# A change to a kernel

A Trainium2 kernel in raw Bass. Each change is traced through the code before it is run; then its result is given, and at the end why.

## The inputs

From the reference program:

~~~python
D_MODEL = 2048
BATCH = 1
SEQ = 512
DEPTH = 1
DEC_BATCH = 8
DEC_SEQ = 1
PAST_LEN = 512
PAGE_SIZE = 128
ATTN_WIDTH = D_MODEL // 2
POOL_WIDTH = D_MODEL - ATTN_WIDTH
N_HEADS = 8
HEAD_DIM = ATTN_WIDTH // N_HEADS // 2
N_QK_HEADS = 2 * N_HEADS
V_DIM = 2 * HEAD_DIM
POOL_WINDOWS = (2, 4, 8, 16)
N_POOL_GROUPS = len(POOL_WINDOWS)
POOL_GROUP = POOL_WIDTH // N_POOL_GROUPS
POOL_STATE = max(POOL_WINDOWS) - 1
PROJ_WIDTH = 3 * ATTN_WIDTH + POOL_WIDTH
D_FF = -(-(8 * D_MODEL) // (3 * 256)) * 256
PLE_DIM = 256
ROPE_THETA = 10000.0
Q_BLOCK = 128
EPS = 1e-6
kernel_name = "hybrid_diffattn_multiscale_pool_decoder_step"
_drawn_inputs = setup_inputs
def setup_inputs(seed: int = 0) -> dict:
    key = jax.random.key(seed)
    ks = jax.random.split(key, 32)
    f = jnp.float32
    n_pages = PAST_LEN // PAGE_SIZE
    n_used = DEC_BATCH * n_pages
    n_pool = n_used + n_used // 4
    nrm = lambda i, shape, s: jax.random.normal(ks[i], shape, f) * s
    page_table = jax.random.permutation(ks[7], n_pool)[:n_used].reshape(DEC_BATCH, n_pages).astype(jnp.int32)
    return {
        "x_prompt": nrm(0, (BATCH, SEQ, D_MODEL), 1.0),
        "x_sample": nrm(1, (DEC_BATCH, DEC_SEQ, D_MODEL), 1.0),
        "p_prompt": nrm(2, (DEPTH, BATCH, SEQ, PLE_DIM), 1.0),
        "p_sample": nrm(3, (DEPTH, DEC_BATCH, DEC_SEQ, PLE_DIM), 1.0),
        "cache_k": nrm(4, (DEPTH, n_pool, PAGE_SIZE, N_QK_HEADS, HEAD_DIM), 1.0),
        "cache_v": nrm(5, (DEPTH, n_pool, PAGE_SIZE, N_HEADS, V_DIM), 1.0),
        "state_pool": nrm(6, (DEPTH, DEC_BATCH, POOL_STATE, POOL_WIDTH), 1.0),
        "page_table": page_table,
        "g_mix": 1.0 + nrm(8, (DEPTH, D_MODEL), 0.02),
        "w_in": nrm(9, (DEPTH, D_MODEL, PROJ_WIDTH), D_MODEL ** -0.5),
        "w_out": nrm(10, (DEPTH, D_MODEL, D_MODEL), D_MODEL ** -0.5),
        "lambda_q1": nrm(11, (DEPTH, HEAD_DIM), 0.1),
        "lambda_k1": nrm(12, (DEPTH, HEAD_DIM), 0.1),
        "lambda_q2": nrm(13, (DEPTH, HEAD_DIM), 0.1),
        "lambda_k2": nrm(14, (DEPTH, HEAD_DIM), 0.1),
        "g_sub": 1.0 + nrm(15, (DEPTH, V_DIM), 0.02),
        "w_pool": nrm(16, (DEPTH, N_POOL_GROUPS, POOL_GROUP, POOL_GROUP), POOL_GROUP ** -0.5),
        "pool_scale": 1.0 + nrm(17, (DEPTH, POOL_WIDTH), 0.02),
        "g_ffn": 1.0 + nrm(18, (DEPTH, D_MODEL), 0.02),
        "w_gate_up": nrm(19, (DEPTH, D_MODEL, 2 * D_FF), D_MODEL ** -0.5),
        "w_down": nrm(20, (DEPTH, D_FF, D_MODEL), D_FF ** -0.5),
        "g_ple": 1.0 + nrm(21, (DEPTH, D_MODEL), 0.02),
        "w_ple_gate": nrm(22, (DEPTH, D_MODEL, D_MODEL), D_MODEL ** -0.5),
        "w_ple_proj": nrm(23, (DEPTH, PLE_DIM, D_MODEL), PLE_DIM ** -0.5),
        "g_final": 1.0 + nrm(24, (D_MODEL,), 0.02),
    }
def setup_inputs(seed=0):
    import zlib
    import numpy as np
    out = dict(_drawn_inputs(seed))
    spreads = {}
    factors = {'g_mix': 2.839,
     'lambda_k2': 3.322,
     'g_sub': 6.166,
     'pool_scale': 5.886,
     'g_ffn': 4.995,
     'g_ple': 8.0,
     'g_final': 2.827}
    for name, (base, spread) in spreads.items():
        noise = np.random.default_rng([zlib.crc32(name.encode()), seed]).standard_normal(out[name].shape)
        drawn = base * np.exp(spread * noise) if base else spread * noise
        out[name] = __import__('jax').numpy.asarray(drawn.astype(out[name].dtype))
    for name, factor in factors.items():
        out[name] = (out[name] * factor).astype(out[name].dtype)
    return out
~~~

## The kernel

This version passes the check below. Parts that the changes do not touch are left out, as marked.

~~~python
from contextlib import ExitStack
import numpy as np
import concourse.bass as bass
from concourse import mybir
ALU = mybir.AluOpType
ACT = mybir.ActivationFunctionType
AX = mybir.AxisListType
F32 = mybir.dt.float32
F32R = mybir.dt.float32r
I32 = mybir.dt.int32
ds = bass.ds
P = 128
D = 2048
SEQ = 512
NB = 8
T = SEQ + NB
HT = T // 2
KD = D // P
NH = 8
HD = 64
AW = NH * P
PW = D - AW
PT = PW // P
WINDOWS = (2, 4, 8, 16)
PS = max(WINDOWS) - 1
# ... lines 26 to 29 left out
NPG = PAST // PAGE
EPS = 1e-6
LAM0 = 0.8 - 0.6
SCALE = HD ** -0.5
BIG = 1e30
SL = 16 * P
# ... lines 36 to 62 left out
C_ID, C_MASK, C_ONE, C_INV = 0, 128, 256, 384
C_WIN = C_INV + PT * 16
C_SEL = C_WIN + PT * 4
C_PAIR = C_SEL + len(WINDOWS) * NB
C_SGN = C_PAIR + NH
C_EPS = C_SGN + 2
C_TURN = C_EPS + 1
PER_HEAD = 2 * NPG
TURN_N = P + PER_HEAD * (NH - 1)
C_ALL = C_TURN + TURN_N
# ... lines 73 to 78 stand in the diff
    return NH + 3 * h + 1
def u_slab(h):
    return NH + 3 * h + 2
def turn(i):
    return i + 2 * sum(i >= u_slab(g) for g in (2, 4, 6))
def pool_turn(t):
    return turn(u_slab(2 * (t // 2 + 1))) - 2 + t % 2
# ... lines 86 to 120 left out
class Slab:
    def __init__(self, number, half=0):
        self.index = number + 2 * half
        self.slot = number % 2
        self.home = 2 if isinstance(number, int) and number == 2 else self.slot
        self.turn = number // 2 + half + (RAW_SLABS if number >= PLE_N else 0)
class Steps:
    def __init__(self, eng, sem):
        self.eng, self.sem, self.base, self.k, self.last = eng, sem, 0, 0, None
    def step(self, ins):
        self.k += 1
        ins.then_inc(self.sem, 1)
        self.last = (self.sem, self.base + self.k)
    def says(self, ins, sem, value):
        ins.then_inc(sem, 1)
        self.last = (sem, value)
    def wait(self):
        self.eng.wait_ge(*self.last)
# ... lines 139 to 154 left out
def layer(nc, x_prompt, x_sample, p_prompt, p_sample, cache_k, cache_v, state_pool, page_table,
# ... lines 156 to 171 left out
    with ExitStack() as ctx:
        def sb(name, shape, dt=F32, where=ctx):
            return where.enter_context(nc.sbuf_tensor(name, shape, dt))
# ... lines 175 to 178 left out
        raw = [sb(f"raw{i}", [P, SL]) for i in range(2)]
        wh = [sb(f"w_high{i}", [P, SL], F32R) for i in range(2)]
        wl = [sb(f"w_low{i}", [P, SL], F32R) for i in range(2)]
# ... lines 182 to 185 left out
        rstd = sb("rstd", [P, T])
        sums = sb("sums", [P, 3 * (T + 16) + T])
        C = sb("constants", [P, C_TURN])
        gains = sb("gains", [P, V_ALL])
# ... lines 190 to 196 left out
        keys = sb("key_pages", [P, NPG, AW])
        with ExitStack() as mixing:
            region = sb("region", [P, KD * T], where=mixing)
# ... lines 200 to 211 left out
        ident = C[:, C_ID:C_ID + P]
        ones = C[:, C_ONE:C_ONE + P]
        eps = C[:, C_EPS:C_EPS + 1]
        sum_sq = sums[:, 0:T]
        sq = [sums[:, (2 + i) * T:(3 + i) * T] for i in range(2)]
        cos_r, sin_r = q_now[:, :], nat[:, :]
        u_row = [sums[:, i * (T + 16):(i + 1) * (T + 16)] for i in range(3)]
# ... lines 219 to 226 stand in the diff
        w_row = late[:, 6144:6656]
        w_turn = [late[:, 6656:7168], small[:, 0:512]]
        e_row = late[0:16, 7168:7168 + PAST]
        by_head = late[:, KD * T - TURN_N:KD * T]
        state = region[0:NB * PS, 0:PW]
        nat_k, nat_v, nat_u = (keys[:, i, :] for i in range(3))
        def part(start, n):
            return small[:, start:start + n]
        k_new = part(512, 64).rearrange("p (h b) -> p h b", h=NH)
        v_new = part(576, 64).rearrange("p (h b) -> p h b", h=NH)
        q_new = part(640, 64).rearrange("p (h b) -> p h b", h=NH)
        u_new = part(704, NH * 23).rearrange("p (h b) -> p h b", h=NH)
        prod_new = part(888, 128)
        s_new = small[0:16, 1016:1024]
        o_past = part(1024, 128)
        state_sum = part(1152, 64)
# ... lines 243 to 257 left out
        gsub = part(1366, 1)
        v_squares = part(1368, 128)
        w_past = part(1368, 128)
        x_ss = part(1368, 16).rearrange("p (c b) -> p c b", c=4)
        x_sum = part(1384, 5)
        x_inv = part(1389, 5)
        x_diag = sums[:, 512:512 + SEQ]
        xs_diag = sums[0:NB, 1024:1024 + NB]
# ... lines 266 to 309 left out
        vec_nat = k_now[0:V_ALL, 0:P]
        lam_in = small[0:1, 0:4 * HD].rearrange("p (a d) -> p a d", a=4)
        lam_pr = small[0:1, 256:256 + 2 * HD].rearrange("p (a d) -> p a d", a=2)
        lam_s = small[0:1, 400:402]
        lam_e = small[0:1, 402:404]
        lam_d = small[0:1, 404:405]
        acc = [ps(f"acc{i}", [P, 2, 512]) for i in range(2)]
        sc = ps("scores", [P, 2, 512])
        mbank = ps("mail_bank", [P, 512])
        obank = ps("o_bank", [P, 512])
# ... lines 320 to 322 left out
        fin_sums = [acc[0][:, 0, 320:321], acc[0][:, 0, 321:322], acc[1][:, 0, 320:321], sc[:, 0, 320:321],
# ... lines 324 to 326 left out
        bank_y = [acc[0][:, 1, 0:HT], acc[1][:, 1, 0:HT]]
        bank_z = [sc[:, 0, 0:HT], sc[:, 1, 0:HT]]
        names = """
            t_scaled t_summed t_high t_low t4_high t4_low out_read part_high part_low sum_done prod_done copied joined cell_sums cell_high cell_low h_saved added first_high first_low rest_high rest_low
            w_low_done o_high_done o_low_done onew_low setup_landed gains_landed rope_landed x_turned state_landed misc_stored
# ... lines 332 to 342 stand in the diff
            new_taken pool_step""".split()
        S = {n: sem(n) for n in names}
        raw_landed = [sem(f"raw_landed{i}") for i in range(2)]
        x_landed = [sem(f"x_landed{i}") for i in range(4)]
        odd_landed = [sem(f"raw_odd_landed{i}") for i in range(2)]
# ... lines 348 to 363 left out
        def src_in(c):
            return w_in_v[:, :, c * P:(c + 1) * P]
        @block.sync
        def _(sp):
            def load(slab, src, first=False):
                if not first:
                    sp.wait_ge(S["w_low_done"], slab.index - 1)
                k = src.shape[1]
                sp.dma_start(raw[slab.slot][:, :].rearrange("p (k n) -> p k n", k=k), src)\
                    .then_inc(raw_landed[slab.slot], 16)
            def load_pages(b, pages, source, landed, free=()):
                numbers = [sp.value_load(pt_sb[0:1, ds(b * NPG + g, 1)], min_val=0,
                                         max_val=cache_k.shape[1] - 1) for g in range(NPG)]
                if free:
                    sp.wait_ge(*free)
                for g, page in enumerate(numbers):
# ... lines 380 to 395 stand in the diff
            load(Slab(3), src_in(3))
            sp.wait_ge(S["x_turned"], 8)
            sp.wait_ge(S["x_squared"], 9)
            sp.dma_start(region[0:NB * PS, 2048:2048 + PW], state_pool[0].rearrange("b s n -> (b s) n"))\
                .then_inc(S["state_landed"], 16)
            sp.dma_start(pool_sample[0, :, 0:PS - 1, :], state_pool[0, :, 1:PS, :])\
                .then_inc(S["misc_stored"], 16)
            sp.dma_start(pt_sb[:, :], page_table.rearrange("b n -> (b n)").rearrange("(a n) -> a n", a=1))\
                .then_inc(S["pt_landed"], 16)
            sp.wait_ge(S["pt_landed"], 16)
            for h in range(4, NH):
                load(Slab(h), src_in(h))
            def load_k(h):
                load(Slab(k_slab(h)), src_in(NH + h))
            def load_v(h):
                load(Slab(v_slab(h)), src_in(2 * NH + h))
# ... lines 412 to 423 left out
            sp.dma_start(by_head, const[:, C_TURN:C_ALL]).then_inc(S["pt_landed"], 16)
# ... lines 425 to 461 left out
            sp.wait_ge(S["pooled_low"], PT)
# ... lines 463 to 467 left out
            def store_act(t, low):
                sp.wait_ge(S["cell_low"], low)
# ... lines 470 to 579 left out
        def _(pe):
            def mm(o, l, r, start=True, stop=True):
                return pe.matmul(o, l, r, start=start, stop=stop)
# ... lines 583 to 588 left out
            def begin(slab, t, first=False):
                pe.wait_ge(S["w_low_done"], slab.index + 1)
                if not first:
                    pe.wait_ge(S["acc_free"], t - 1)
            def part_of(slab, pair, t, ks, waits=None):
                for k in ks:
                    if waits:
                        waits(k)
                    ins = product(pair, wh[slab.home][:, k * P:(k + 1) * P],
                                  wl[slab.home][:, k * P:(k + 1) * P],
                                  xh[:, k, :], xl[:, k, :], k == 0, k == KD - 1)
                    if k == KD - 1:
                        ins.then_inc(S["acc_ready"], 1)
                return ins
            def whole(slab, pair, t, waits=None, first=False):
                begin(slab, t, first)
                part_of(slab, pair, t, range(KD), waits)
            def stats(phase):
                pe.wait_ge(S["pool_summed"], KD * phase)
                squares = sum_sq_ple if phase == 2 else sum_sq
                for a in (0, 1):
                    bank = sc[:, a, 0:HT] if phase == 2 else (mbank, obank)[a][:, 0:HT]
                    ins = mm(bank, ones, squares[:, a * HT:(a + 1) * HT])
                ins.then_inc(S["stats_ready"], 1)
            pe.wait_ge(S["setup_landed"], 32)
# ... lines 614 to 621 stand in the diff
                if k >= 2:
# ... lines 623 to 643 stand in the diff
                pe.wait_ge(S["gains_ready"], 1)
                for b in range(4):
                    mm(mbank[:, b * P:(b + 1) * P], ones, x_diag[:, b * P:(b + 1) * P])
                mm(obank[:, 0:NB], ones[0:NB, :], xs_diag).then_inc(S["x_spread"], 1)
            def sum_state():
                pe.wait_ge(S["state_landed"], 16)
                pe.wait_ge(S["x_copied"], KD)
                for t in range(PT):
                    g = t * len(WINDOWS) // PT
                    ins = mm(sc[:, 0, t * NB:(t + 1) * NB], region[0:NB * PS, 2048 + t * P:2048 + (t + 1) * P],
                             C[0:NB * PS, C_SEL + g * NB:C_SEL + (g + 1) * NB])
# ... lines 655 to 681 stand in the diff
            def k_natural(h):
                pe.wait_ge(S["rotated"], NH + h + 1)
                mail_turn("k", h)
                for b in range(4):
                    ins = pe.transpose(mbank[:, b * P:(b + 1) * P], k_home(h)[:, b * P:(b + 1) * P], ident)
# ... lines 687 to 693 left out
            def scores(g, b):
                if b == 0:
                    pe.wait_ge(S["rotated"], NH + g + 1)
# ... lines 697 to 711 left out
            def values(g, b):
                pe.wait_ge(S["mail_free"], MAIL[f"t{b}", g] + 1)
# ... lines 714 to 739 left out
            def own_values(g):
                pe.wait_ge(S["mail_free"], MAIL["pv1", g] + 1)
# ... lines 742 to 1015 left out
            def turn_p():
                pe.wait_ge(S["p_landed"], 32)
                for k in (0, 1):
                    bank = (mbank, obank)[k]
                    for b in range(4):
                        pe.transpose(bank[:, b * P:(b + 1) * P], p_nat[:, b, k * P:(k + 1) * P], ident)
                    ins = pe.transpose(sc[:, 0, SC_P + k * NB:SC_P + (k + 1) * NB], ps_nat[:, k * P:(k + 1) * P], ident[0:NB, 0:NB])
                ins.then_inc(S["p_turned"], 1)
            def first_two():
                def tile(s, n):
                    k = X_ORDER[n]
                    if s == 0:
                        pe.wait_ge(S["x_low"], 2 * KD + n + 1)
                    col = slice(place_of(k) * P, (place_of(k) + 1) * P)
                    ins = product(acc[s], wh[s][:, col], wl[s][:, col], xh[:, k, :], xl[:, k, :], n == 0, n == KD - 1)
# ... lines 1031 to 1046 stand in the diff
                pe.wait_ge(S["w_low_done"], PLE_N + 1)
                tile(0, HK)
                pe.wait_ge(S["w_low_done"], PLE_N + 2)
                tile(1, HK)
                for n in range(HK + 1, KD):
                    if n == HK + 4:
                        pe.wait_ge(S["root_ready"], 2)
# ... lines 1054 to 1070 left out
            def project(j, s):
# ... lines 1072 to 1074 left out
                if s > 0 or not is_first(j):
                    pe.wait_ge(S["proj_free"], m)
# ... lines 1077 to 1080 left out
                ins.then_inc(S["proj_ready"], 1)
            def turn_y(m, s):
                pe.wait_ge(S["hg_ready"], m + 1)
                if not is_first(m):
                    pe.wait_ge(S["y_taken"], m)
                for b in range(4):
                    pe.transpose(mbank[:, b * P:(b + 1) * P], hg_row[s][:, b * P:(b + 1) * P], ident)
                pe.transpose(obank[0:NB, 0:P], hg_row[s][:, SEQ:T], ident).then_inc(S["y_turned"], 1)
# ... lines 1089 to 1097 left out
            pe.wait_ge(S["p_low"], 2)
            pe.wait_ge(S["root_ready"], 2)
# ... lines 1100 to 1124 left out
            def half_projection(i):
# ... lines 1126 to 1133 left out
                ins.then_inc(S["proj_ready"], 1)
            def half_turn(i):
                s, a, tokens, n = quarter(i)
                pe.wait_ge(S["hg_ready"], KD - 2 + i + 1)
                pe.wait_ge(S["y_taken"], KD - 2 + i)
# ... lines 1139 to 1142 left out
                ins.then_inc(S["y_turned"], 1)
# ... lines 1144 to 1149 left out
            for i in range(4):
# ... lines 1151 to 1158 left out
                if i == 2:
                    pe.wait_ge(S["pool_summed"], KD * 2 + KD)
                    row_sums(sum_sq, (0, 1), True, True).then_inc(S["fin_stats"], 1)
# ... lines 1162 to 1168 left out
            row_sums(sq[1], (2, 3, 4), False, True).then_inc(S["fin_stats"], 1)
        @block.scalar
        def _(act):
            A = Steps(act, S["act_step"])
            def high(slab, n=KD):
                act.wait_ge(raw_landed[slab.slot], 16 * (slab.turn + 1))
                act.activation(wh[slab.home][:, 0:n * P], raw[slab.slot][:, 0:n * P], ACT.Copy).then_inc(S["w_high_done"], 1)
            def square(phase, m, slot, number=None):
# ... lines 1177 to 1179 left out
                row = h_all[:, ds(m, 1), :].rearrange("p a t -> p (a t)")
                if phase == 2:
                    act.activation(sq_ple[slot], halves(row), ACT.Square).then_inc(S["squared"], 1)
                else:
                    act.activation(sq[slot], row, ACT.Square).then_inc(S["squared"], 1)
            def x_high(k, gain):
                act.activation(xh[:, k, :], h_all[:, k, :], ACT.Copy,
                               scale=gains[:, gain + k:gain + k + 1]).then_inc(S["x_high"], 1)
            def root(phase):
                act.wait_ge(S["stats_ready"], phase)
                if phase == 2:
                    act.activation(halves(rstd[:, :]), sc_t, ACT.Sqrt, scale=1.0 / D, bias=eps).then_inc(S["root_ready"], 1)
                else:
                    for a in (0, 1):
                        ins = act.activation(rstd[:, a * HT:(a + 1) * HT], (mbank, obank)[a][:, 0:HT], ACT.Sqrt,
                                             scale=1.0 / D, bias=eps)
                    ins.then_inc(S["root_ready"], 1)
            for v, at, n in ((g_mix[0], V_MIX, 16), (g_ffn[0], V_FFN, 16), (g_ple[0], V_PLE, 16),
                             (g_final, V_FINAL, 16), (pool_scale[0], V_POOL, 8), (g_sub[0], V_SUB, 1)):
                act.dma_start(vec_nat[at:at + n, :], v.rearrange("(k p) -> k p", p=P))\
                    .then_inc(S["gains_landed"], 16)
            for i, v in enumerate((lq1, lk1, lq2, lk2)):
# ... lines 1202 to 1226 stand in the diff
                    act.wait_ge(S["rotated"], n)
                for q in range(4):
                    o = q + 1 - 2 * (q % 2)
                    ins = act.activation(halves(v_now[32 * q:32 * q + 32, :]), acc[t % 2][32 * o:32 * o + 32, :, 0:HT], ACT.Copy)
                ins.then_inc(S["swapped"], 1)
            def high_in(i):
                act.wait_ge(S["acc_ready"], turn(i - 2) + 1)
# ... lines 1234 to 1241 stand in the diff
            act.activation(qb[0:NB, 512:1024], sc[0:NB, 1, :], ACT.Copy).then_inc(S["q_copied"], 1)
            act.wait_ge(S["q_copied"], 2)
            act.dma_start(q_rows, qb[0:NB, :]).then_inc(S["q_stored"], 16)
            def swap_k(h):
                if h:
                    act.wait_ge(S["mail_ready"], MAIL["v", h - 1] + 1)
                swap(NH + h, turn(k_slab(h)))
# ... lines 1249 to 1253 left out
            def exps(g, b):
# ... lines 1255 to 1258 left out
                for c in (0, 1):
                    ins = act.activation(probs[:, c, 0:n], sc[:, c, 0:n], ACT.Exp, bias=top[:, c:c + 1],
                                         scale=-1.0, accum_out=esum[:, 4 * c + b:4 * c + b + 1])
# ... lines 1262 to 1267 left out
            def store_v(g):
                act.wait_ge(S["mail_free"], MAIL["v", g] + 1)
# ... lines 1270 to 1278 left out
            def sample_exp(g):
# ... lines 1280 to 1282 left out
                act.activation(e_row, mbank[0:16, :], ACT.Exp, bias=min_past[:, g:g + 1], scale=-1.0,
                               accum_out=sum_past[:, g:g + 1]).then_inc(S["mail_free"], 1)
            def square_o(g):
                act.wait_ge(S["o_ready"], 4 * g + 4)
                act.wait_ge(S["e_inv_ready"], g + 1)
                for b in range(4):
                    ins = act.activation(probs[:, 0, b * P:(b + 1) * P], obank[:, b * P:(b + 1) * P], ACT.Square,
                                         scale=e_inv[:, b:b + 1], accum_out=o_ss[:, b:b + 1])
                A.step(ins)
                A.wait()
                act.activation(o_root, o_ss, ACT.Sqrt, scale=1.0 / P, bias=eps).then_inc(S["o_squared"], 1)
# ... lines 1294 to 1341 left out
            def mixed_high(t, pair):
                act.wait_ge(S["mixed_ready"], t - MIXED + 1)
                act.activation(halves(xh[:, NH + t, :]), pair[:, :, 0:HT], ACT.Copy,
                               scale=gains[:, V_POOL + t:V_POOL + t + 1]).then_inc(S["pooled_high"], 1)
# ... lines 1346 to 1399 left out
            def t_scale(k, *which):
                if 2 <= k < HK - 1:
                    act.wait_ge(S["t_low"], 3 * (k - 1))
                for a in which:
                    tile = k + HK * a
                    act.activation(b_rows(k)[a], h_all[:, tile, :], ACT.Copy,
                                   scale=gains[:, V_FFN + tile:V_FFN + tile + 1]).then_inc(S["t_scaled"], 1)
# ... lines 1407 to 1413 left out
            def x_high_half(k):
                act.wait_ge(S["out_read"], k + 1)
                act.activation(xh[:, k, 0:HT], h_all[:, k, 0:HT], ACT.Copy,
                               scale=gains[:, V_FFN + k:V_FFN + k + 1]).then_inc(S["x_high"], 1)
# ... lines 1418 to 1586 left out
            def ple(j, more=True):
                for s in (0, 1):
# ... lines 1589 to 1595 left out
                    act.activation(hg_row[s], h_all[:, ds(m, 1), :].rearrange("p a t -> p (a t)"), ACT.Copy,
                                   scale=gains[:, ds(m + V_FINAL, 1)]).then_inc(S["hg_ready"], 1)
# ... lines 1598 to 1602 left out
                    act.wait_ge(S["y_turned"], m + 1)
                    act.activation(ys_nat[:, ds(m * P, P)], obank[0:NB, 0:P], ACT.Copy)
                    act.activation(h_all[:, ds(m, 1), 0:SEQ], mbank[:, :].rearrange("p (a n) -> p a n", a=1),
                                   ACT.Copy).then_inc(S["y_taken"], 1)
            with act.Fori(0, KD // 2 - 1) as j:
                ple(j)
            def half_column(i):
# ... lines 1610 to 1620 left out
                act.activation(hg_row[s][:, tokens], tile, ACT.Copy,
                               scale=gains[:, m + V_FINAL:m + V_FINAL + 1]).then_inc(S["hg_ready"], 1)
                act.activation(sq[s][:, tokens], tile, ACT.Square).then_inc(S["squared"], 1)
# ... lines 1624 to 1628 left out
                act.wait_ge(S["y_turned"], done)
                if a:
                    act.activation(ys_nat[:, m * P:(m + 1) * P], obank[0:NB, 0:P], ACT.Copy)
                act.activation(h_all[:, m, a * 2 * P:(a + 1) * 2 * P], mbank[:, a * 2 * P:(a + 1) * 2 * P],
                               ACT.Copy).then_inc(S["y_taken"], 1)
            def finish_root(a):
                act.wait_ge(S["fin_stats"], a + 1)
                for b in ((0, 1), (2, 3, 4))[a]:
                    n = NB if b == 4 else P
                    act.activation(fin[0:n, b:b + 1], fin_sums[b], ACT.Sqrt, scale=1.0 / D,
                                   bias=eps[0:n, :]).then_inc(S["fin_root"], 1)
                if not a:
                    act.activation(fin[:, 6:7], eps, ACT.Sigmoid)
            def finish(a):
                act.wait_ge(S["fin_inv"], 2 * a + 1)
                act.wait_ge(S["y_taken"], KD + 2 * a)
                if a:
                    act.wait_ge(S["w_low_done"], Slab(PLE_N + KD - 1).index + 1)
# ... lines 1647 to 1655 left out
        def _(dve):
            V = Steps(dve, S["dve_step"])
            tt, stt, ts = dve.tensor_tensor, dve.scalar_tensor_tensor, dve.tensor_scalar
            def low(slab, n=KD):
                dve.wait_ge(S["w_high_done"], slab.index + 1)
                tt(wl[slab.home][:, 0:n * P], raw[slab.slot][:, 0:n * P], wh[slab.home][:, 0:n * P].bitcast(F32),
                   ALU.subtract).then_inc(S["w_low_done"], 1)
            def x_low(k, src, scalar, base):
                dve.wait_ge(S["x_high"], base + k + 1)
                if scalar is None:
                    ins = tt(xl[:, k, :], src, xh[:, k, :].bitcast(F32), ALU.subtract)
                else:
                    ins = stt(out=xl[:, k, :], in0=src, scalar=scalar, in1=xh[:, k, :].bitcast(F32),
                              op0=ALU.mult, op1=ALU.subtract)
                ins.then_inc(S["x_low"], 1)
            def norm_split(phase, gain, base, k):
                x_low(k, h_all[:, k, :], gains[:, gain + k:gain + k + 1], base)
# ... lines 1673 to 1730 stand in the diff
                    V.step(ts(sgnlam, C[0:16, C_SGN + 1:C_SGN + 2], neglam[0:16, :], C[0:16, C_SGN:C_SGN + 1], ALU.mult, ALU.add))
            V.wait()
            dve.tensor_copy(q_new, q_all[:, :, SEQ:T]).then_inc(S["new_taken"], 1)
            V.step(ts(cos_r, cos_r, -1.0 / SCALE, None, ALU.mult))
            V.step(ts(sin_r, sin_r, -1.0 / SCALE, None, ALU.mult))
# ... lines 1736 to 1744 left out
            def soften(g, b):
# ... lines 1746 to 1750 left out
                dve.tensor_reduce(top, sc[:, :, 0:n + P], AX.X, ALU.min).then_inc(S["maxed"], 1)
# ... lines 1752 to 1769 left out
            def take_v(h):
# ... lines 1771 to 1774 left out
                dve.tensor_copy(v_new[:, h, :], v_now[:, SEQ:T]).then_inc(S["v_ready"], 1)
            def take_u(h):
# ... lines 1777 to 1780 left out
                dve.tensor_copy(u_new[:, h, :], u_row[0][:, 16 + SEQ - PS:16 + T]).then_inc(S["u_taken"], 1)
            def pool_u(h):
# ... lines 1783 to 1796 left out
                stt(out=dest[:, 16:T], in0=a[:, 32:536], scalar=1.0 / win, in1=u[:, 32:536], op0=ALU.mult,
                    op1=ALU.subtract).then_inc(S["u_taken"], 1)
            def sum_pages(g):
                dve.wait_ge(S["mail_ready"], MAIL["x", g] + 1)
                dve.tensor_reduce(o_past[:, g * 16:(g + 1) * 16], mbank[:, 0:PER_HEAD * NH].rearrange("p (r n) -> p r n", n=NPG),
                                  AX.X, ALU.add).then_inc(S["mail_free"], 1)
# ... lines 1803 to 1896 left out
                V.says(dve.tensor_copy(s_new, mbank[0:16, 0:NB]), S["mail_free"], MAIL["new", NH - 1] + 1)
# ... lines 1898 to 1975 left out
                tt(tile, pair[:, :, 0:HT], tile, ALU.add).then_inc(S["acc_free"], 1)
# ... lines 1977 to 2146 left out
            def entry():
                raw11, raw12, raw21, raw22 = raws(0)
                k, b2 = HK - 1, b_rows(HK - 1)[1]
                dve.wait_ge(raw_landed[1], 16 * (BASE + 1))
# ... lines 2151 to 2188 left out
            def landings_of(n, odd):
                return (0 if odd else BASE) + NS // 2 + 2 * ((n - NS) // 2 + 1)
            def ple_row(n):
                k = X_ORDER[n]
                dve.wait_ge(S["x_high"], 2 * KD + n + 1)
# ... lines 2194 to 2200 stand in the diff
                dve.wait_ge(S[high], count)
                tt(quarter_of(wl[s], False, a), quarter_of(raw[s], False, a), quarter_of(wh[s], False, a).bitcast(F32),
                   ALU.subtract).then_inc(S[signal], 1)
            for v in range(ND):
                n, q = NS + v, len(resident(v // 4)[1])
# ... lines 2206 to 2237 left out
            def wp_low(j):
                dve.wait_ge(S["wp_high"], j + 1)
                tt(act_l[:, 2, 0:512], wp_raw, act_h[:, 2, 0:512].bitcast(F32), ALU.subtract).then_inc(S["wp_low"], 1)
            dve.wait_ge(S["p_turned"], 1)
            dve.tensor_copy(p_turn[:, :, SEQ:T], sc[:, 0, SC_P:SC_P + 2 * NB].rearrange("p (k b) -> p k b", k=2)).then_inc(S["p_copied"], 1)
            for k, bank in enumerate((mbank, obank)):
                dve.tensor_copy(p_turn[:, k, 0:SEQ], bank[:, :]).then_inc(S["p_copied"], 1)
            for k in (0, 1):
                dve.wait_ge(S["p_high"], k + 1)
                tt(act_l[:, k, :], p_turn[:, k, :], act_h[:, k, :].bitcast(F32), ALU.subtract).then_inc(S["p_low"], 1)
            wp_low(0)
            def ple(j, more=True):
                for s in (0, 1):
# ... lines 2251 to 2254 left out
                    dve.wait_ge(S["proj_ready"], m + 1)
# ... lines 2256 to 2352 left out
~~~

## The check

Each version is built for the chip and then run in the instruction-level simulator with its race detector on. The run must end, and the outputs must be finite and agree with the reference within bounds. A version can fail by a data race, a semaphore race, a deadlock, NaN or inf, wrong values, a read of memory that it has not written, or a refusal by the build. The simulator fills memory that was never written with NaN and refuses most reads of bytes that still belong to an earlier tile.

## Change 1, to the kernel above

~~~diff
--- before.py
+++ after.py
@@ -73,6 +73,9 @@
 V_MIX, V_FFN, V_PLE, V_FINAL, V_POOL, V_SUB = 0, 16, 32, 48, 64, 72
 V_ALL = 73
 LEAD = 6
+OPEN = 4
+EARLY_QUARTERS = 2
+SECOND_ROWS = (5, 7, 9, 11, 12, 13, 15)
 def k_slab(h):
     return NH + 3 * h
 def v_slab(h):
@@ -219,8 +222,8 @@
         q_all = region[:, 0:NH * T].rearrange("p (h t) -> p h t", h=NH)
         k_all = region[:, NH * T:2 * NH * T].rearrange("p (h t) -> p h t", h=NH)
         h_all = late.rearrange("p (k t) -> p k t", k=KD)
-        x_nat = [region[:, i * 2048:(i + 1) * 2048].rearrange("p (b n) -> p b n", b=4) for i in range(3)]
-        xs_nat = region[0:NB, 3 * 2048:3 * 2048 + D]
+        x_nat = [region[:, i * 2048:(i + 1) * 2048].rearrange("p (b n) -> p b n", b=4) for i in range(4)]
+        xs_nat = keys[0:NB, 0:2, :].rearrange("p g n -> p (g n)")
         pages_v = late[:, 0:NPG * AW].rearrange("p (g n) -> p g n", g=NPG)
         qb = late[:, 4096:5120]
         probs = late[:, 5120:6144].rearrange("p (c k) -> p c k", c=2)
@@ -332,11 +335,11 @@
             h_spilled x_low dotted mail_ready naturals_stored
             pooled_low p_landed wp_landed p_copied wp_low nat_stored v_stored y_stored acc_free
             acc_ready pool_summed stats_ready setup_turned x_copied gains_ready
-            state_summed state_ready lam_ready neglam_summed rotated mail_free root_ready
+            state_summed rest_landed lam_ready neglam_summed rotated mail_free root_ready
             lam_landed pt_landed x_squared x_summed x_rooted x_diagonal x_spread x_read mix_landed mixed_ready exped scored q_stored qb_landed combined o_scaled o_ready
             new_products q_turned q_copied e_inv_ready s_minned deltas deltas_exped coefs w_past_clear
             neglam_ready naturals u_taken onew_squared onew_scaled onew_high naturals_copied
-            p_turned act_low_done proj_free proj_ready hg_ready y_taken y_turned p_low fin_stats
+            p_turned quarter_landed proj_free proj_ready hg_ready y_taken y_turned p_low fin_stats
             act_step w_high_done x_high lam_summed lam_exped swapped maxed multiplied v_ready
             o_squared pooled_high silued act_product
             act_high_done wp_high p_high h_done squared fin_root fin_inv y_scaled dve_step
@@ -380,16 +383,16 @@
                     sp.dma_start(pages[:, g, :], source[ds(page, 1), :, :].rearrange("a t n -> t (a n)"))\
                         .then_inc(landed[g], 16)
             xp = x_prompt[0].rearrange("(b p) n -> p b n", p=P)
-            sp.dma_start(C[:, :], const[:, 0:C_TURN]).then_inc(S["setup_landed"], 16)
+            sp.dma_start(C[:, 0:P], const[:, 0:P]).then_inc(S["setup_landed"], 16)
             sp.dma_start(xs_nat, x_sample.rearrange("b s n -> (b s) n")).then_inc(S["setup_landed"], 16)
             sp.dma_start(x_nat[0], xp[:, :, 0:512]).then_inc(x_landed[0], 16)
-            load(Slab(0), src_in(0), first=True)
-            sp.dma_start(x_nat[1], xp[:, :, 512:1024]).then_inc(x_landed[1], 16)
+            first = raw[0][:, :].rearrange("p (k n) -> p k n", k=KD)
+            sp.dma_start(first[:, 0:OPEN, :], src_in(0)[:, 0:OPEN, :]).then_inc(S["quarter_landed"], 16)
+            sp.dma_start(first[:, OPEN:KD, :], src_in(0)[:, OPEN:KD, :]).then_inc(raw_landed[0], 16)
             load(Slab(1), src_in(1), first=True)
-            sp.dma_start(x_nat[2], xp[:, :, 1024:1536]).then_inc(x_landed[2], 16)
-            sp.wait_ge(S["x_turned"], 4)
-            sp.wait_ge(S["x_squared"], 5)
-            sp.dma_start(x_nat[0], xp[:, :, 1536:2048]).then_inc(x_landed[3], 16)
+            for c in (1, 2, 3):
+                sp.dma_start(x_nat[c], xp[:, :, c * 512:(c + 1) * 512]).then_inc(x_landed[c], 16)
+            sp.dma_start(C[:, P:C_TURN], const[:, P:C_TURN]).then_inc(S["rest_landed"], 16)
             load(Slab(2), src_in(2))
             sp.dma_start(q_now[:, :], rope[:, 0, :]).then_inc(S["rope_landed"], 16)
             sp.dma_start(nat[:, :], rope[:, 1, :]).then_inc(S["rope_landed"], 16)
@@ -614,8 +617,9 @@
             for k in range(KD):
                 ins = pe.transpose(mbank[:, k * NB:(k + 1) * NB], xs_nat[:, k * P:(k + 1) * P], ident[0:NB, 0:NB])
             ins.then_inc(S["setup_turned"], 1)
-            pe.wait_ge(S["gains_landed"], 16 * 6)
-            pe.transpose(obank[:, 0:V_ALL], vec_nat, ident[0:V_ALL, 0:V_ALL]).then_inc(S["setup_turned"], 1)
+            def turn_gains():
+                pe.wait_ge(S["gains_landed"], 16 * 6)
+                pe.transpose(obank[:, 0:V_ALL], vec_nat, ident[0:V_ALL, 0:V_ALL]).then_inc(S["setup_turned"], 1)
             def turn_x(k):
                 if k % 4 == 0:
                     pe.wait_ge(x_landed[k // 4], 16)
@@ -623,21 +627,23 @@
                     pe.wait_ge(S["x_copied"], k - 1)
                 for b in range(4):
                     ins = pe.transpose(sc[:, k % 2, b * P:(b + 1) * P],
-                                       x_nat[k // 4 % 3][:, b, k % 4 * P:(k % 4 + 1) * P], ident)
+                                       x_nat[k // 4][:, b, k % 4 * P:(k % 4 + 1) * P], ident)
                 ins.then_inc(S["x_turned"], 1)
             def x_waits(base):
                 return lambda k: pe.wait_ge(S["x_low"], base + k + 1)
             def dense(i, n):
                 slab = Slab(i)
                 if n == 0:
-                    begin(slab, turn(i), i < 2)
-                ins = part_of(slab, acc[turn(i) % 2], turn(i), (2 * n, 2 * n + 1), x_waits(0) if i < 2 else None)
+                    begin(slab, turn(i))
+                ins = part_of(slab, acc[turn(i) % 2], turn(i), (2 * n, 2 * n + 1))
                 if i == u_slab(NH - 1) and n == KD // 4 - 1:
                     ins.then_inc(S["x_read"], 1)
             def row(i, k):
                 slab = Slab(i)
                 if k == 0:
-                    begin(slab, i, True)
+                    pe.wait_ge(S["first_low"], i + 1)
+                elif k == OPEN:
+                    pe.wait_ge(S["w_low_done"], i + 1)
                 part_of(slab, acc[i], i, (k,), x_waits(0))
             def spread_rstd():
                 pe.wait_ge(S["x_diagonal"], 5)
@@ -655,27 +661,31 @@
                 ins.then_inc(S["state_summed"], 1)
                 pe.wait_ge(S["lam_ready"], 1)
                 mm(sc[:, 1, 0:1], ones[0:1, :], lam_d).then_inc(S["neglam_summed"], 1)
-            for k in range(4):
+            turn_x(0)
+            turn_gains()
+            for k in range(1, OPEN):
                 turn_x(k)
-            for k in range(4, KD):
-                turn_x(k)
-                row(0, k - 4)
-                if k >= 12:
-                    row(1, 2 * k - 24)
-                    row(1, 2 * k - 23)
-            for k in range(12, KD):
+            for i in (0, 1):
+                for k in range(OPEN):
+                    row(i, k)
+            turn_x(OPEN)
+            turn_x(OPEN + 1)
+            second = iter(range(OPEN, KD))
+            for k in range(OPEN, KD):
+                if k + 2 < KD:
+                    turn_x(k + 2)
                 row(0, k)
-                if k < 14:
-                    row(1, k - 4)
-            for k in range(10, 14):
+                if k in SECOND_ROWS:
+                    row(1, next(second))
+            for k in second:
                 row(1, k)
-            spread_rstd()
-            row(1, 14)
-            row(1, 15)
-            sum_state()
             for h in range(2, NH):
                 for n in range(KD // 2):
                     dense(h, n)
+                    if h == 2 and n == 5:
+                        spread_rstd()
+                if h == 3:
+                    sum_state()
             def mail_turn(name, g):
                 if MAIL[name, g]:
                     pe.wait_ge(S["mail_free"], MAIL[name, g])
@@ -1031,16 +1041,16 @@
                     if n == KD - 1:
                         ins.then_inc(S["acc_ready"], 1)
                 pe.wait_ge(S["added"], 6 * (ND - 1))
-                pe.wait_ge(S["first_low"], 1)
+                pe.wait_ge(S["first_low"], EARLY_QUARTERS + 1)
                 tile(0, 0)
                 tile(0, 1)
                 pe.wait_ge(S["added"], 6 * ND)
-                pe.wait_ge(S["first_low"], 2)
+                pe.wait_ge(S["first_low"], EARLY_QUARTERS + 2)
                 tile(1, 0)
                 tile(1, 1)
                 for n in range(2, HK):
                     if n == 4:
-                        pe.wait_ge(S["first_low"], 4)
+                        pe.wait_ge(S["first_low"], EARLY_QUARTERS + 4)
                     tile(0, n)
                     tile(1, n)
                 stats(2)
@@ -1202,25 +1212,45 @@
                 act.dma_start(lam_in[:, i, :], v).then_inc(S["lam_landed"], 16)
             act.wait_ge(S["setup_landed"], 32)
             act.activation(sums[0:NB, 0:D], xs_nat, ACT.Square, accum_out=x_sum[0:NB, 4:5]).then_inc(S["x_squared"], 1)
-            act.wait_ge(S["lam_summed"], 1)
-            act.activation(lam_e, lam_s, ACT.Exp).then_inc(S["lam_exped"], 1)
-            act.wait_ge(S["gains_ready"], 1)
-            act.wait_ge(S["x_squared"], 1)
-            act.activation(x_inv[0:NB, 4:5], x_sum[0:NB, 4:5], ACT.Sqrt, scale=1.0 / D,
-                           bias=eps[0:NB, :]).then_inc(S["x_rooted"], 1)
-            for k in range(KD):
+            def open_high(i, first):
+                part = slice(0, OPEN * P) if first else slice(OPEN * P, SL)
+                act.activation(wh[i][:, part], raw[i][:, part], ACT.Copy)\
+                    .then_inc(S["first_high" if first else "w_high_done"], 1)
+            def square_x(k):
                 c, b = divmod(k, 4)
+                act.wait_ge(x_landed[c], 16)
+                act.wait_ge(S["x_squared"], max(k - 2, 1))
+                act.activation(sums[:, b * 512:(b + 1) * 512], x_nat[c][:, b, :], ACT.Square,
+                               accum_out=x_ss[:, c, b:b + 1]).then_inc(S["x_squared"], 1)
+            def take_x(k):
                 act.wait_ge(S["x_copied"], k + 1)
                 x_high(k, V_MIX)
-                if k in (1, 8, 13):
-                    high(Slab(k // 6))
-                act.wait_ge(x_landed[c], 16)
-                act.wait_ge(S["x_squared"], max(k - 2, 1))
-                act.activation(sums[:, b * 512:(b + 1) * 512], x_nat[c % 3][:, b, :], ACT.Square,
-                               accum_out=x_ss[:, c, b:b + 1]).then_inc(S["x_squared"], 1)
+            act.wait_ge(S["quarter_landed"], 16)
+            open_high(0, True)
+            act.wait_ge(S["gains_ready"], 1)
+            take_x(0)
+            take_x(1)
+            act.wait_ge(raw_landed[0], 16)
+            open_high(0, False)
+            take_x(2)
+            take_x(3)
+            act.wait_ge(raw_landed[1], 16)
+            open_high(1, True)
+            open_high(1, False)
+            for k in range(OPEN):
+                square_x(k)
+            for k in range(OPEN, KD):
+                take_x(k)
+                square_x(k)
+                if k == 13:
+                    high(Slab(2))
             act.dma_start(h_spill, late).then_inc(S["h_spilled"], 16)
-            act.wait_ge(S["x_summed"], 1)
-            act.activation(x_inv[:, 0:4], x_sum[:, 0:4], ACT.Sqrt, scale=1.0 / D, bias=eps).then_inc(S["x_rooted"], 1)
+            def root_x():
+                act.wait_ge(S["rest_landed"], 16)
+                act.wait_ge(S["x_summed"], 1)
+                act.activation(x_inv[:, 0:4], x_sum[:, 0:4], ACT.Sqrt, scale=1.0 / D, bias=eps).then_inc(S["x_rooted"], 1)
+                act.activation(x_inv[0:NB, 4:5], x_sum[0:NB, 4:5], ACT.Sqrt, scale=1.0 / D,
+                               bias=eps[0:NB, :]).then_inc(S["x_rooted"], 1)
             def swap(n, t):
                 act.wait_ge(S["acc_ready"], t + 1)
                 if n:
@@ -1234,8 +1264,13 @@
                 high(Slab(i))
             for h in range(NH):
                 swap(h, h)
-                if h:
+                if h == 0:
+                    root_x()
+                else:
                     high_in(h + 2)
+                if h == 1:
+                    act.wait_ge(S["lam_summed"], 1)
+                    act.activation(lam_e, lam_s, ACT.Exp).then_inc(S["lam_exped"], 1)
             act.wait_ge(S["q_turned"], 1)
             act.wait_ge(S["h_spilled"], 16)
             act.activation(qb[0:NB, 0:512], sc[0:NB, 0, :], ACT.Copy).then_inc(S["q_copied"], 1)
@@ -1673,58 +1708,88 @@
             def invert_root(phase):
                 dve.wait_ge(S["root_ready"], phase)
                 V.step(dve.reciprocal(rstd[:, :], rstd[:, :]))
+            def copy_x(k):
+                dve.wait_ge(S["x_turned"], k + 1)
+                dve.tensor_copy(h_all[:, k, 0:SEQ], sc[:, k % 2, :]).then_inc(S["x_copied"], 1)
+            def open_low(i, first):
+                part = slice(0, OPEN * P) if first else slice(OPEN * P, SL)
+                dve.wait_ge(S["first_high" if first else "w_high_done"], i + 1)
+                tt(wl[i][:, part], raw[i][:, part], wh[i][:, part].bitcast(F32), ALU.subtract)\
+                    .then_inc(S["first_low" if first else "w_low_done"], 1)
+            def split_x(k):
+                norm_split(0, V_MIX, 0, k)
+            dve.wait_ge(S["setup_turned"], 1)
+            V.step(dve.tensor_copy(h_all[:, :, SEQ:T], mbank[:, 0:KD * NB].rearrange("p (k b) -> p k b", k=KD)))
+            copy_x(0)
+            dve.wait_ge(S["setup_turned"], 2)
+            V.says(dve.tensor_copy(gains[:, :], obank[:, 0:V_ALL]), S["gains_ready"], 1)
+            copy_x(1)
+            open_low(0, True)
+            V.wait()
+            split_x(0)
+            copy_x(2)
+            split_x(1)
+            copy_x(3)
+            split_x(2)
+            split_x(3)
+            open_low(1, True)
+            open_low(0, False)
+            open_low(1, False)
+            for k in range(OPEN, KD):
+                copy_x(k)
+                split_x(k)
+                if k == 14:
+                    low(Slab(2))
+            V.step(ts(gsub, gains[:, V_SUB:V_SUB + 1], 1.0 - LAM0, None, ALU.mult))
             dve.wait_ge(S["lam_landed"], 16 * 4)
             V.step(tt(lam_pr, lam_in[:, 0:4:2, :], lam_in[:, 1:4:2, :], ALU.mult))
             V.wait()
             dve.tensor_reduce(lam_s, lam_pr, AX.X, ALU.add).then_inc(S["lam_summed"], 1)
-            dve.wait_ge(S["setup_turned"], 1)
-            V.step(dve.tensor_copy(h_all[:, :, SEQ:T], mbank[:, 0:KD * NB].rearrange("p (k b) -> p k b", k=KD)))
-            dve.wait_ge(S["setup_turned"], 2)
-            V.says(dve.tensor_copy(gains[:, :], obank[:, 0:V_ALL]), S["gains_ready"], 1)
-            V.wait()
-            V.step(ts(gsub, gains[:, V_SUB:V_SUB + 1], 1.0 - LAM0, None, ALU.mult))
-            dve.wait_ge(S["lam_exped"], 1)
-            V.step(tt(lam_d, lam_e[:, 1:2], lam_e[:, 0:1], ALU.subtract))
-            V.wait()
-            ts(lam_d, lam_d, -LAM0, None, ALU.add).then_inc(S["lam_ready"], 1)
-            for k in range(KD):
-                dve.wait_ge(S["x_turned"], k + 1)
-                dve.tensor_copy(h_all[:, k, 0:SEQ], sc[:, k % 2, :]).then_inc(S["x_copied"], 1)
-                if k in (2, 9, 14):
-                    low(Slab(k // 6))
-                if k:
-                    norm_split(0, V_MIX, 0, k - 1)
-            norm_split(0, V_MIX, 0, KD - 1)
             dve.wait_ge(S["x_squared"], 17)
             dve.tensor_reduce(x_sum[:, 0:4], x_ss.rearrange("p c b -> p b c"), AX.X, ALU.add).then_inc(S["x_summed"], 1)
-            dve.wait_ge(S["x_rooted"], 2)
-            V.step(dve.reciprocal(x_inv[:, 0:4], x_inv[:, 0:4]))
-            V.step(dve.reciprocal(x_inv[0:NB, 4:5], x_inv[0:NB, 4:5]))
-            V.wait()
-            for b in range(4):
-                ts(x_diag[:, b * P:(b + 1) * P], ident, x_inv[:, b:b + 1], None, ALU.mult).then_inc(S["x_diagonal"], 1)
-            ts(xs_diag, ident[0:NB, 0:NB], x_inv[0:NB, 4:5], None, ALU.mult).then_inc(S["x_diagonal"], 1)
-            dve.wait_ge(S["x_spread"], 1)
-            V.step(dve.tensor_copy(rstd[:, 0:SEQ], mbank[:, :]))
-            V.step(dve.tensor_copy(rstd[:, SEQ:T], obank[:, 0:NB]))
-            V.wait()
-            dve.wait_ge(S["rope_landed"], 32)
-            V.step(stt(out=cos_r, in0=cos_r, scalar=-SCALE, in1=rstd[:, :], op0=ALU.mult, op1=ALU.mult))
-            V.step(stt(out=sin_r, in0=sin_r, scalar=-SCALE, in1=rstd[:, :], op0=ALU.mult, op1=ALU.mult))
-            V.wait()
             def rotate(n, t, dest):
                 dve.wait_ge(S["swapped"], n + 1)
                 V.says(tt(halves(dest), acc[t % 2][:, :, 0:HT], halves(cos_r), ALU.mult), S["acc_free"], t + 1)
                 V.step(tt(v_now[:, :], v_now[:, :], sin_r, ALU.mult))
                 V.wait()
                 V.says(tt(dest, dest, v_now[:, :], ALU.add), S["rotated"], n + 1)
+            def invert_x():
+                dve.wait_ge(S["x_rooted"], 2)
+                V.step(dve.reciprocal(x_inv[:, 0:4], x_inv[:, 0:4]))
+                V.step(dve.reciprocal(x_inv[0:NB, 4:5], x_inv[0:NB, 4:5]))
+                V.wait()
+                for b in range(4):
+                    ts(x_diag[:, b * P:(b + 1) * P], ident, x_inv[:, b:b + 1], None, ALU.mult).then_inc(S["x_diagonal"], 1)
+                ts(xs_diag, ident[0:NB, 0:NB], x_inv[0:NB, 4:5], None, ALU.mult).then_inc(S["x_diagonal"], 1)
+            def take_rstd():
+                dve.wait_ge(S["x_spread"], 1)
+                V.step(dve.tensor_copy(rstd[:, 0:SEQ], mbank[:, :]))
+                V.step(dve.tensor_copy(rstd[:, SEQ:T], obank[:, 0:NB]))
+                V.wait()
+                for table in (cos_r, sin_r):
+                    V.step(stt(out=table, in0=table, scalar=-SCALE, in1=rstd[:, :], op0=ALU.mult, op1=ALU.mult))
+                for h in (0, 1):
+                    V.step(stt(out=q_all[:, h, :], in0=q_all[:, h, :], scalar=-SCALE, in1=rstd[:, :],
+                               op0=ALU.mult, op1=ALU.mult))
+                V.wait()
+            dve.wait_ge(S["rope_landed"], 32)
             for h in range(NH):
                 rotate(h, h, q_all[:, h, :])
-                if h:
+                if h == 0:
+                    invert_x()
+                else:
                     low(Slab(h + 2))
                 if h == 1:
+                    V.wait()
+                    take_rstd()
+                if h == 2:
+                    dve.wait_ge(S["lam_exped"], 1)
+                    V.step(tt(lam_d, lam_e[:, 1:2], lam_e[:, 0:1], ALU.subtract))
+                    V.wait()
+                    ts(lam_d, lam_d, -LAM0, None, ALU.add).then_inc(S["lam_ready"], 1)
+                if h == 3:
                     dve.wait_ge(S["state_summed"], 1)
-                    dve.tensor_copy(state_sum, sc[:, 0, 0:PT * NB]).then_inc(S["state_ready"], 1)
+                    V.step(dve.tensor_copy(state_sum, sc[:, 0, 0:PT * NB]))
                     dve.wait_ge(S["neglam_summed"], 1)
                     V.says(dve.tensor_copy(neglam[:, :], sc[:, 1, 0:1]), S["neglam_ready"], 1)
                     V.wait()
@@ -2194,7 +2259,7 @@
                 stt(out=xl[:, k, :], in0=h_all[:, k, :], scalar=gains[:, V_PLE + k:V_PLE + k + 1],
                     in1=xh[:, k, :].bitcast(F32), op0=ALU.mult, op1=ALU.subtract).then_inc(S["x_low"], 1)
             def first_low(s, a, count):
-                dve.wait_ge(S["first_high"], count)
+                dve.wait_ge(S["first_high"], EARLY_QUARTERS + count)
                 tt(quarter_of(wl[s], True, a), quarter_of(raw[s], True, a), quarter_of(wh[s], True, a).bitcast(F32),
                    ALU.subtract).then_inc(S["first_low"], 1)
             def rest_low(s, a, count, high, signal):
~~~

### Trace

1. Hunks in order.
   - Constants `OPEN=4`, `EARLY_QUARTERS=2`, `SECOND_ROWS` (7 entries).
   - `x_nat` becomes four pieces of `region`; `xs_nat` moves to `keys`.
   - Names: `rest_landed` and `quarter_landed` come in, `state_ready` and `act_low_done` go.
   - SP: constants are split (`C[:, 0:P]`, then the rest), slab 0 is split at 4 of 16 rows, and x pieces 1 to 3 are loaded without waits.
   - PE: `turn_gains`, `x_nat[k // 4]`, the `row` waits, the order of rows; `spread_rstd` moves into head 2 and `sum_state` after head 3.
   - PE late part: `first_low` waits are offset by 2.
   - ACT: `open_high`, `square_x`, `take_x`, `root_x` after `swap(0)`, the lambda exponential at h == 1.
   - DVE: `open_low`, the new opening, `invert_x` at h == 0, `take_rstd` at h == 1, `lam_d` at h == 2, the state copy at h == 3; the late `first_low` is offset by 2.

2. Does `x_nat` fit? `region` is KD*T = 16*520 = 8320 columns and 4*2048 = 8192, so it does. `xs_nat` is `keys[0:8, 0:2, :]`, 2*1024 = 2048 = D columns. Its readers are the setup transposes (DVE waits `setup_turned` 1) and the ACT square (`x_squared` 1). The later fills of `keys` are in left-out lines; SP passes `x_squared` 9 and `x_turned` 8 before the remaining loads, which follows both reads.

3. Removed names: does anything still use `state_ready` or `act_low_done`? The printed users of `state_ready` were rewritten with the diff. Left-out lines cannot be judged.

4. Constants. The first 128 columns hold the identity, covered by `setup_landed` 32. `ones`, `eps` and `C_SEL` arrive with `rest_landed`, waited by ACT in `root_x`. PE's first `ones` use is `spread_rstd`, behind `x_diagonal` 5, behind `x_rooted` 2, behind that wait. `C_SEL` is read by PE still later. This is closed.

5. Slab 0 and 1 counts. `quarter_landed` 16 gates `open_high(0, True)`; `raw_landed[0]` 16 gates the rest. Slab 2 has turn 1, so `high(Slab(2))` waits 32: 16 from the rest of slab 0 and 16 from slab 2. `load(Slab(2))` waits `w_low_done` 1, which is `open_low(0, False)`; the DVE subtract of the first quarter of slab 0 was issued earlier, and `first_low` 1 precedes it on that in-order queue. `w_low_done` reads 1, 2, 3 for slabs 0, 1, 2. `first_high` and `first_low` each gain 2, matched by `EARLY_QUARTERS`.

6. Does the opening deadlock?
   - PE: `turn_x(0)`, `turn_gains`, `turn_x(1)`, then `turn_x(2)` waits `x_copied` 1 and `turn_x(3)` waits 2.
   - DVE copies 0, then takes the gains, then copies 1, then `open_low(0, True)` needs `first_high` 1, which ACT gives before it waits `gains_ready`.
   - `split_x(0)` needs `x_high` 1 from `take_x(0)`. `split_x(3)` needs `x_high` 4, after `raw_landed[0]`.
   - Middle trip k = 8: `turn_x(10)` waits `x_copied` 9, copied by DVE without a PE row; `row(0, 8)` waits `x_low` 9.
   - Rows of slab 1: seven in the loop (4 to 10), then 11 to 15. `row(0, 15)` gives `acc_ready` 1 before `row(1, 15)` gives 2.
   There is no cycle.

7. Squares: `square_x(k)` rewrites `sums` slot b of trip k-4, whose count is k-2, the wait made. DVE waits 17 before reducing. `x_diag` at `sums[:, 512:1024]` is written after `x_rooted` 2, itself after `x_summed`. This is ordered.

8. Head loop progress. `dense(2, 0)` waits `w_low_done` 3 and `acc_free` 1, from `rotate(0)`. At n == 5 `spread_rstd` needs `x_diagonal` 5 from `invert_x`, after `rotate(0)`; `root_x` follows `swap(0)`. DVE then does `rotate(1)`, `low(Slab(3))`, and waits `x_spread` 1, which PE gives. `lam_ready` is signalled at h == 2, needed by PE after head 3; `lam_exped` comes at ACT h == 1. There is no cycle.

9. Values of heads 0 and 1. They are rotated with bare tables and then multiplied by `-SCALE` and `rstd`; heads 2 onward use tables that carry both. The later `-1.0 / SCALE` step finds the same tables as before. `V.wait()` on `rotated` 2 precedes the rescale, so the values agree.

10. `sum_state` moved: is its source still intact? It reads `region[0:NB * PS, 2048 + t * P:2048 + (t + 1) * P]` for t = 0..7, columns 2048 to 3071 of partitions 0 to 119. `q_all[:, h, :]` is columns h*520 to (h+1)*520 of the same `region`:
    - head 0: 0 to 519
    - head 2: 1040 to 1559
    - head 3: 1560 to 2079
    - head 4: 2080 to 2599
    Head 3 overlaps the state in columns 2048 to 2079, the left quarter of the t = 0 operand.

11. What orders `rotate(3)` against `sum_state`? PE finishes `dense(3, 7)`, whose last product increments `acc_ready` to 4, and only then reaches `pe.wait_ge(S["state_landed"], 16)`, `x_copied`, and the eight state matmuls. ACT's `swap(3)` waits `acc_ready` 4 and raises `swapped` to 4; DVE's `rotate(3, ...)` waits `swapped` 4 and writes `dest`, first by `cos_r`, then by the add. The DVE wait `state_summed` 1 stands in the `h == 3` block after `rotate(3)` and after `low(Slab(5))`. So the release of `rotate(3)` is an increment issued before the state matmuls, and none of their completions is waited on first. In the old code `sum_state` preceded `dense(2, ...)` and DVE waited `state_summed` at h == 1, which put the reads before `rotate(3)`; that ordering left with the move.

12. Could an indirect chain close it? `low(Slab(4))` at h == 2 depends on raw loads and ACT's split, not on PE's state matmuls. `acc_free` goes from DVE to PE, the wrong way. `x_spread` belongs to head 2. PE's in-order completion does not help, since the matmuls of `sum_state` are issued after the signal. The Trainium skill's architecture overview says engines run in parallel and meet only through semaphores; here none stands between.

13. The state load itself: SP's DMA into columns 2048 to 3071 signals `state_landed`, whose printed waiter is PE's `sum_state`. SP's later loads of slabs 4 onward do not wait for it, and the skill's DMA page says that two DMAs are not ordered by the queue.

14. Remaining places: `sum_state` writes `sc`, after `x_copied` 16, and DVE copies it after `state_summed` 1 and `neglam_summed` 1. `rotate(4)` comes after DVE's `state_summed` wait, so it is safe. `q_all` heads 0 to 2 miss the state.

15. Weighing: no step shows a hang or a build refusal earlier. The fault is the unordered DVE write of head 3 into columns 2048 to 2079 against PE's read; it exists on every schedule as a missing order, so a detector should report it. Wrong pool sums of sampled rows could be the consequence if it went unreported. The forecast is a data race at head 3.

Verdict before the run: it fails with a data race (chance of passing: 4 in 100).

### Result

The version failed with a data race.

~~~text
RaceCondition: Single-core race (core 0)
WRITE(region) without proper synchronization with prior op READ(region) which is PE instruction #471, but this WRITE is only synchronized with PE instructions through #470.
Prior Instruction I-2059 :  PE Matmult wait:S[x_copied]>=16 out=[dt.float32@scores_set:[[1024, 128], [1, 8]]] in=[dt.float32@constants_set+544:[[587, 120], [1, 8]], dt.float32@region_set+2048:[[8320, 120], [1, 128]]] start_tensor_calc=True stop_tensor_calc=True tile_size=(128, 128) tile_position=(0, 0) 
Current Instruction I-13767 : DVE TensorTensor wait:S[swapped]>=4 out=[dt.float32@region_set+1560:[[8320, 128], [1, 520]]] in=[dt.float32@acc1_set:[[1024, 128], [512, 2], [1, 260]], dt.float32@q_now_set:[[520, 128], [1, 520]]] op=AluOpType.mult  update:S[acc_free]++1
~~~

## Trying a fix

Step 11 found it: PE #471, the first state matmul, reads `region` from column 2048, while the write at +1560 by 520 is `rotate(3)`, released through #470 by `swapped` 4. The eight reads must precede `acc_ready` 4, so `sum_state` belongs after head 2.

~~~diff
--- before.py
+++ after.py
@@ -685,5 +685,5 @@
                     if h == 2 and n == 5:
                         spread_rstd()
-                if h == 3:
+                if h == 2:
                     sum_state()
             def mail_turn(name, g):
~~~

The state matmuls now precede `dense(3, 0)`, so `acc_ready` 4, `swapped` 4 and `rotate(3)` follow them and the landed state DMA. PE waits `lam_ready` one head earlier; DVE gives it after `rotate(2)` and `low(Slab(4))`, which need only `acc_ready` 3 and slab 4's load, so no cycle appears. Heads 0 to 2 end at column 1559. The remaining risk is a later fault, likely in left-out waits or the shifted `first_high` counts. Chance of passing: 77 in 100.

The patched version passed the check.

The run confirms that the reported pair is gone and that no fault was hidden behind it; it was not run on a chip. The patch cures the fault, giving up head 3's products ahead of the state matmuls. The try's "must precede `acc_ready` 4" is too strict: moving DVE's wait on `state_summed` ahead of `rotate(3)` would also order the reads before that write; it is untested. The forecast's "need only" is false: `rotate(2)` also follows `x_spread` 1, and `lam_ready` also needs `lam_exped` 1.

## Why change 1 failed

The rule, from the Trainium skill's architecture overview, is that engines are ordered only by semaphores. An increment says nothing of matmuls issued after it.

In the kernel before, `sum_state()` preceded `dense(2, 0)` and DVE waited `state_summed` at h == 1, before heads 3 to 5 wrote there.

A chip could be harmed too: that page calls unsynchronised access a real hazard. Whether the timing there would corrupt anything was not tested.

The trace in hindsight. The forecast was right, and steps 10 and 11 decided it: both hold, and the message confirms them.

The state DMA against `rotate(3)` was not reported. The patched version orders it, since PE waits `state_landed` in `sum_state()` before the products of head 3, whose last one releases `rotate(3)`. Steps 2 and 3 left open what left-out lines do with `keys` and the removed names; the pass of the patched version, which keeps those parts, settles that for the check.

To carry over. When a read of a shared buffer is moved later on one engine, list every later writer of its columns by offset and check that each is ordered after the read: either the signal that releases the writer is raised after the read, or a wait on the read's own semaphore stands before the first such write, not after it in the same loop trip.
